# A change to a kernel

A Trainium2 kernel in Tile for eight cores. Each change is traced through the code before it is run; then its result is given, and at the end why.

## The inputs

From the reference program:

~~~python
D_MODEL = 1024
BATCH = 1
SEQ = 1024
DEPTH = 1
CHUNK = 64
Q_BLOCK = 128
ATT_WIDTH = D_MODEL // 2
N_DIFF_HEADS = 4
DIFF_HEAD_DIM = ATT_WIDTH // (2 * N_DIFF_HEADS)
GMLP_WIDTH = D_MODEL - ATT_WIDTH
N_GMLP_GROUPS = 4
GMLP_GROUP_DIM = GMLP_WIDTH // N_GMLP_GROUPS
GMLP_CHUNK = 128
IN_WIDTH = 3 * ATT_WIDTH + 2 * GMLP_WIDTH
D_FF = 2816
CONV_WIDTH = 3
ROPE_THETA = 10000.0
LN_EPS = 1e-5
DEEPNORM_ALPHA = (2 * DEPTH) ** 0.25
DEEPNORM_BETA = (8 * DEPTH) ** -0.25
kernel_name = "hybrid_diffattn_gmlp_convffn_deepnorm"
_first_inputs = setup_float32
_narrow_inputs = setup_float32
~~~

The reference program's inputs, by name, type and shape, before any split over the cores:

~~~text
x: bfloat16 [1, 1024, 1024]
w_in: bfloat16 [1, 1024, 2560]
lambda_q1: bfloat16 [1, 64]
lambda_k1: bfloat16 [1, 64]
lambda_q2: bfloat16 [1, 64]
lambda_k2: bfloat16 [1, 64]
subln_g: bfloat16 [1, 128]
gmlp_ln_g: bfloat16 [1, 512]
gmlp_ln_b: bfloat16 [1, 512]
w_spatial: bfloat16 [1, 4, 128, 128]
b_spatial: bfloat16 [1, 4, 128]
w_out: bfloat16 [1, 1024, 1024]
ln1_g: bfloat16 [1, 1024]
ln1_b: bfloat16 [1, 1024]
w_gate: bfloat16 [1, 1024, 2816]
w_up: bfloat16 [1, 1024, 2816]
conv_w: bfloat16 [1, 3, 2816]
conv_b: bfloat16 [1, 2816]
w_down: bfloat16 [1, 2816, 1024]
ln2_g: bfloat16 [1, 1024]
ln2_b: bfloat16 [1, 1024]
~~~

## The kernel

This version passes the check below.

~~~python
import math
import numpy as np
import ml_dtypes
import concourse.bass as bass
from concourse import mybir
F32 = mybir.dt.float32
BF = mybir.dt.bfloat16
ACT = mybir.ActivationFunctionType
ALU = mybir.AluOpType
AX = mybir.AxisListType
ALPHA = 2.0 ** 0.25
LAMBDA_INIT = 0.8 - 0.6 * math.exp(-0.3 * 0)
EPS = 1e-5
ALL8 = ("core_a", "core_b", "hbm")
GROUPS = [list(range(8))]
NEG = -1e30
def input_shard_spec():
    return {
        "w_gate": (None, None, ALL8),
        "w_up": (None, None, ALL8),
        "conv_w": (None, None, ALL8),
        "conv_b": (None, ALL8),
    }
def _bf(a):
    return np.ascontiguousarray(np.asarray(a, dtype=np.float32).astype(ml_dtypes.bfloat16))
def _tables():
    pos = np.arange(1024, dtype=np.float64)
    inv = 1.0 / (10000.0 ** (np.arange(0, 64, 2, dtype=np.float64) / 64))
    ang = pos[None, :] * inv[:, None]
    cos = np.tile(np.cos(ang), (4, 1)).reshape(128, 2, 512)
    sin = np.tile(np.sin(ang), (4, 1)).reshape(128, 2, 512)
    trig = np.stack([cos, sin], axis=2)
    ident = np.eye(128)
    rot = np.zeros((64, 64))
    for j in range(32):
        rot[j + 32, j] = -1.0
        rot[j, j + 32] = 1.0
    sc = np.ones((1, 128))
    sc[0, :64] = 0.125
    big_r = np.zeros((128, 128))
    big_r[:64, :64] = rot
    big_r[64:, 64:] = rot
    tri = np.triu(np.ones((128, 128)))
    mats = np.stack([ident, ident * sc, big_r * sc, tri], axis=1)
    return _bf(trig), _bf(mats)
def kernel(tc, ins, outs):
    nc = tc.nc
    out = outs[0]
    trig_np, mats_np = _tables()
    trig_d = nc.inline_tensor(trig_np, name="trig_const")
    mats_d = nc.inline_tensor(mats_np, name="mats_const")
    E = mybir.EngineType
    x = ins["x"][0]
    w_in = ins["w_in"][0]
    pid = nc.sync.partition_id()
    head = pid // 2
    def after(later, earlier, sync=True):
        tc.add_manual_dep(later.ins, earlier.ins.name, mybir.DependencyInfo(
            mybir.DependencyClass.Sync if sync else mybir.DependencyClass.NoSync, mybir.DependencyReason.DATA), reason="order")
    with tc.sbuf_pool(name="sb", bufs=1) as pool, tc.sbuf_pool(name="wk", bufs=2) as work, \
            tc.psum_pool(name="pa", bufs=2) as pa, tc.psum_pool(name="pb", bufs=4) as pb, \
            tc.manual_schedule(engines={E.PE, E.Activation, E.DVE, E.SP, E.Pool}):
        def bank(name, dt=F32, shape=None):
            return pb.tile(shape or [128, 512], dt, name=name, tag="B")
        def wide(name):
            return pa.tile([128, 1024], F32, name=name, tag="A")
        mats = pool.tile([128, 4, 128], BF, name="mats")
        nc.scalar.dma_start(out=mats[:], in_=mats_d[:, :, :])
        nc.scalar.preload_act_table_set("gelu_and_others")
        ident = mats[:, 0, :]
        x_row = pool.tile([128, 8, 1024], BF, name="x_row", tag="big1")
        w_qk = pool.tile([128, 8, 128], BF, name="w_qk")
        w_v = pool.tile([128, 8, 128], BF, name="w_v")
        trig = pool.tile([128, 2, 2, 512], BF, name="trig")
        x_own = pool.tile([128, 1024], BF, name="x_own")
        def load_x(a):
            nc.sync.dma_start(out=x_row[:, a, :], in_=x[128 * a:128 * a + 128, :])
        for a in range(4):
            load_x(a)
        nc.sync.dma_start(out=w_qk[:, :, 0:64], in_=w_in[:, bass.ds(pid * 64, 64)].rearrange("(k p) c -> p k c", p=128))
        nc.sync.dma_start(out=w_qk[:, :, 64:128], in_=w_in[:, bass.ds(pid * 64 + 512, 64)].rearrange("(k p) c -> p k c", p=128))
        nc.sync.dma_start(out=trig[:, 0], in_=trig_d[:, 0])
        for a in range(4, 8):
            load_x(a)
        nc.sync.dma_start(out=w_v[:], in_=w_in[:, bass.ds(head * 128 + 1024, 128)].rearrange("(k p) c -> p k c", p=128))
        nc.sync.dma_start(out=trig[:, 1], in_=trig_d[:, 1])
        nc.sync.dma_start(out=x_own[:], in_=x[bass.ds(pid * 128, 128), :])
        w_zb = pool.tile([128, 8, 1024], BF, name="w_zb", tag="w_zb")
        w_sp = pool.tile([128, 4, 128], BF, name="w_sp")
        bs_bc = pool.tile([128, 512], BF, name="bs_bc")
        for h in (1, 0):
            nc.sync.dma_start(out=w_zb[:, :, h * 512:h * 512 + 512],
                              in_=w_in[:, 1536 + h * 512:2048 + h * 512].rearrange("(k p) c -> p k c", p=128))
            if h == 1:
                nc.sync.dma_start(out=w_sp[:], in_=ins["w_spatial"][0].rearrange("g t s -> t g s"))
                nc.sync.dma_start(out=bs_bc[:], in_=ins["b_spatial"].rearrange("o g t -> o (g t)").broadcast_to([128, 512]))
        w_o = pool.tile([128, 8, 1024], BF, name="w_o", tag="big1")
        for h in (1, 0):
            nc.sync.dma_start(out=w_o[:, 4 * h:4 * h + 4, :],
                              in_=ins["w_out"][0, 512 * h:512 * h + 512, :].rearrange("(k p) c -> p k c", p=128))
        w_g = pool.tile([128, 8, 352], BF, name="w_g")
        w_u = pool.tile([128, 8, 352], BF, name="w_u")
        zero = pool.tile([128, 512], BF, name="zero")
        nc.vector.memset(zero[:], 0.0)
        vec = pool.tile([37, 128], BF, name="vec")
        nc.vector.memset(vec[:], 0.0)
        lamv = pool.tile([128, 4, 64], BF, name="lamv")
        for i, n in enumerate(["lambda_q1", "lambda_k1", "lambda_q2", "lambda_k2"]):
            nc.gpsimd.dma_start(out=lamv[:, i, :], in_=ins[n][0:1, :].broadcast_to([128, 64]))
        nc.gpsimd.dma_start(out=vec[17:21, :], in_=ins["gmlp_ln_g"][0].rearrange("(k p) -> k p", p=128))
        nc.gpsimd.dma_start(out=vec[21:25, :], in_=ins["gmlp_ln_b"][0].rearrange("(k p) -> k p", p=128))
        nc.gpsimd.dma_start(out=vec[16:17, :], in_=ins["subln_g"][0:1, :])
        nc.gpsimd.dma_start(out=vec[0:8, :], in_=ins["ln1_g"][0].rearrange("(k p) -> k p", p=128))
        nc.gpsimd.dma_start(out=vec[8:16, :], in_=ins["ln1_b"][0].rearrange("(k p) -> k p", p=128))
        CB = 25
        for ft, n in ((0, 128), (1, 128), (2, 96)):
            nc.gpsimd.dma_start(out=vec[CB + 3 * ft:CB + 3 + 3 * ft, 0:n], in_=ins["conv_w"][0, :, ft * 128:ft * 128 + n])
        nc.gpsimd.dma_start(out=vec[CB + 9:CB + 11, :], in_=ins["conv_b"][0, 0:256].rearrange("(t f) -> t f", f=128))
        nc.gpsimd.dma_start(out=vec[CB + 11:CB + 12, 0:96], in_=ins["conv_b"][0:1, 256:352])
        qk_aug = pool.tile([128, 2, 1024], BF, name="qk_aug")
        nc.vector.memset(qk_aug[64:97, :, :], 0.0)
        nc.vector.memset(qk_aug[64:65, 1, :], 1.0)
        qv = qk_aug[96:97, 0, :].rearrange("p (b c) -> p b c", c=128)
        kv = qk_aug[96:97, 1, :].rearrange("p (b c) -> p b c", c=128)
        nc.vector.memset(qv[:, :, 0:64], NEG)
        nc.vector.memset(kv[:, :, 64:128], 1.0)
        negm = pool.tile([128, 8, 128], BF, name="negm")
        nc.vector.memset(negm[:], 0.0)
        v_aug = pool.tile([128, 8, 129], BF, name="v_aug")
        nc.vector.memset(v_aug[:, :, 128:129], 1.0)
        eps = pool.tile([128, 1], F32, name="eps")
        nc.vector.memset(eps[:], EPS)
        ones = pool.tile([128, 128], BF, name="ones")
        nc.vector.memset(ones[:], 1.0)
        ax = pool.tile([128, 1024], BF, name="ax")
        nc.gpsimd.tensor_scalar(ax[:], x_own[:], ALPHA, None, ALU.mult)
        o_send = pool.tile([128, 8, 128], BF, name="o_send")
        o_recv = pool.tile([128, 8, 128], BF, name="o_recv")
        x1T_send = pool.tile([128, 8, 128], BF, name="x1T_send")
        NP, KP = 4, 2
        KORD = (0, 1, 4, 5, 2, 3, 6, 7)
        h_send = [pool.tile([128, 1024], BF, name=f"h_send{i}") for i in range(3)]
        h_recv = [pool.tile([128, 8, 128], BF, name=f"h_recv{i}") for i in range(3)]
        y_send = pool.tile([128, 1024], BF, name="y_send")
        nc.gpsimd.memset(h_send[2][96:128, :], 0.0)
        xT = pool.tile([128, 8, 1024], BF, name="xT", tag="xT")
        pT = pool.tile([128, 8, 1024], BF, name="pT", tag="pT")
        with tc.collective(replica_groups=GROUPS, sems=1, shared_outs=[o_recv[:]]) as cc:
            def tr(b):
                tps = [bank("tp0", BF, [128, 5, 128]), bank("tp1", BF, [128, 3, 128])]
                for k in range(8):
                    nc.tensor.transpose(tps[k // 5][:, k % 5, :], x_row[:, b, k * 128:k * 128 + 128], ident)
                nc.vector.tensor_copy(xT[:, 0:5, b * 128:b * 128 + 128], tps[0][:])
                nc.scalar.copy(xT[:, 5:8, b * 128:b * 128 + 128], tps[1][:])
            def warm(n):
                wm = wide("warm")
                for i in range(n):
                    nc.tensor.matmul(wm[:, 0:512], zero[:, 0:128], zero[:], start=True, stop=True)
            def proj(h):
                cs = slice(h * 512, h * 512 + 512)
                qk_ps = bank("qk_ps")
                for k in range(8):
                    nc.tensor.matmul(qk_ps[:], w_qk[:, k, :], xT[:, k, cs], start=(k == 0), stop=(k == 7))
                qk_sb = work.tile([128, 512], BF, name="qk_sb")
                nc.scalar.copy(qk_sb[:], qk_ps[:])
                return qk_sb
            def turn(h, qk_sb):
                qa = work.tile([128, 512], BF, name="qa")
                qb = work.tile([128, 512], BF, name="qb")
                nc.vector.tensor_tensor(qa[:], qk_sb[:], trig[:, h, 0], ALU.mult)
                nc.vector.tensor_tensor(qb[:], qk_sb[:], trig[:, h, 1], ALU.mult)
                return qa, qb
            def rope(h, ab):
                cs = slice(h * 512, h * 512 + 512)
                r_ps = bank("r_ps")
                nc.tensor.matmul(r_ps[:], mats[:, 1, :], ab[0][:], start=True, stop=False)
                nc.tensor.matmul(r_ps[:], mats[:, 2, :], ab[1][:], start=False, stop=True)
                nc.scalar.copy(qk_aug[0:64, 0, cs], r_ps[0:64, :])
                nc.vector.tensor_copy(qk_aug[0:64, 1, cs], r_ps[64:128, :])
            def v_proj(h):
                v_ps = bank("v_ps", F32, [128, 4, 128])
                for b in range(4):
                    rb = h * 4 + b
                    for k in range(8):
                        nc.tensor.matmul(v_ps[:, b, :], xT[:, k, rb * 128:rb * 128 + 128], w_v[:, k, :],
                                         start=(k == 0), stop=(k == 7))
                return v_ps
            def v_copy(h, v_ps):
                nc.scalar.copy(v_aug[:, h * 4:h * 4 + 4, 0:128], v_ps[:])
            def scores(i, s_ps, o):
                qs = slice(i * 128, i * 128 + 128)
                for c0 in range(0, i * 128, 512):
                    c1 = min(c0 + 512, i * 128)
                    nc.tensor.matmul(s_ps[:, o + c0:o + c1], qk_aug[0:65, 0, qs], qk_aug[0:65, 1, c0:c1], start=True, stop=True)
                nc.tensor.matmul(s_ps[:, o + i * 128:o + i * 128 + 128], qk_aug[0:97, 0, qs], qk_aug[0:97, 1, qs], start=True, stop=True)
                nc.vector.tensor_reduce(negm[:, i, 64:65], s_ps[:, o:o + i * 128 + 128], AX.X, ALU.max, negate=True)
            def put_max(i0, i1):
                m_ps = bank("m_ps")
                for i in range(i0, i1):
                    nc.tensor.matmul(m_ps[:, (i - i0) * 128:(i - i0) * 128 + 128], negm[:, i, :], ident, start=True, stop=True)
                nc.scalar.copy(qk_aug[64:65, 0, i0 * 128:i1 * 128], m_ps[64:65, 0:(i1 - i0) * 128])
            def probs(js, i0, i1):
                w = (i1 - i0) * 128
                st = bank("st_ps")
                for n, j in enumerate(js):
                    o = n * w
                    ks = slice(j * 128, j * 128 + 128)
                    if j >= i0:
                        d = o + (j - i0) * 128
                        nc.tensor.matmul(st[:, d:d + 128], qk_aug[0:97, 1, ks], qk_aug[0:97, 0, ks], start=True, stop=True)
                        if j + 1 < i1:
                            nc.tensor.matmul(st[:, d + 128:o + w], qk_aug[0:65, 1, ks], qk_aug[0:65, 0, (j + 1) * 128:i1 * 128],
                                             start=True, stop=True)
                    else:
                        nc.tensor.matmul(st[:, o:o + w], qk_aug[0:65, 1, ks], qk_aug[0:65, 0, i0 * 128:i1 * 128], start=True, stop=True)
                if len(js) > 1 and js[-1] <= i0:
                    nc.scalar.activation(pT[:, js[0]:js[-1] + 1, i0 * 128:i1 * 128],
                                         st[:, 0:len(js) * w].rearrange("p (j q) -> p j q", q=w), ACT.Exp)
                else:
                    for n, j in enumerate(js):
                        o = max(j - i0, 0) * 128
                        nc.scalar.activation(pT[:, j, i0 * 128 + o:i1 * 128], st[:, n * w + o:n * w + w], ACT.Exp)
            rec = pool.tile([128, 8], F32, name="rec")
            def attend(i0):
                o_ps = bank("o_ps", F32, [128, 2, 256])
                for n in range(2):
                    i = i0 + n
                    for j in range(i + 1):
                        nc.tensor.matmul(o_ps[:, n, 0:129], pT[:, j, i * 128:i * 128 + 128], v_aug[:, j, :],
                                         start=(j == 0), stop=(j == i))
                nc.vector.reciprocal(rec[:, i0:i0 + 2], o_ps[:, :, 128])
                nc.vector.tensor_tensor(o_send[:, i0:i0 + 2, :], o_ps[:, :, 0:128],
                                        rec[:, i0:i0 + 2].unsqueeze(2).broadcast_to([128, 2, 128]), ALU.mult)
            lp = pool.tile([128, 2, 64], F32, name="lp")
            ls = pool.tile([128, 2], F32, name="ls")
            le = pool.tile([128, 2], F32, name="le")
            nlam = pool.tile([128, 1], F32, name="nlam")
            warm(5)
            for b in range(4):
                tr(b)
            nc.vector.tensor_tensor(lp[:], lamv[:, 0::2, :], lamv[:, 1::2, :], ALU.mult)
            nc.vector.tensor_reduce(ls[:], lp[:], AX.X, ALU.add)
            tr(4)
            ab = turn(0, proj(0))
            tr(5)
            rope(0, ab)
            tr(6)
            tr(7)
            s_a, s_b = wide("s_a"), wide("s_b")
            scores(0, s_a, 0)
            scores(2, s_b, 0)
            scores(3, s_a, 512)
            scores(1, s_b, 512)
            qk_sb = proj(1)
            put_max(0, 4)
            ab = turn(1, qk_sb)
            v0 = v_proj(0)
            rope(1, ab)
            v_copy(0, v0)
            xoT = pool.tile([128, 8, 128], BF, name="xoT")
            tpo = bank("tpo", BF, [128, 8, 128])
            for k in range(8):
                nc.tensor.transpose(tpo[:, k, :], x_own[:, k * 128:k * 128 + 128], ident)
            nc.vector.tensor_copy(xoT[:], tpo[:])
            for i in (4, 5):
                scores(i, wide("s_w"), 0)
            vg = pool.tile([128, 512], F32, name="vg")
            g_ps = bank("g_ps")
            for k in range(8):
                nc.tensor.matmul(g_ps[:], xoT[:, k, :], w_zb[:, k, 512:1024], start=(k == 0), stop=(k == 7))
            nc.scalar.activation(vg[:], g_ps[:], ACT.Gelu)
            nc.scalar.preload_act_table_set("natural_log_exp_and_others")
            for j in range(4):
                probs([j], 0, 4)
            scores(6, wide("s_w"), 0)
            v1 = v_proj(1)
            put_max(4, 6)
            v_copy(1, v1)
            scores(7, wide("s_w"), 0)
            for js in ([0, 1], [2, 3], [4], [5]):
                probs(js, 4, 6)
            put_max(6, 8)
            attend(0)
            attend(2)
            st = pool.tile([128, 4, 6], F32, name="st")
            mv = pool.tile([128, 4, 2], F32, name="mv")
            rs = pool.tile([128, 4], F32, name="rs")
            for g in range(4):
                nc.vector.bn_stats(st[:, g, :], vg[:, g * 128:g * 128 + 128])
            for g in range(4):
                nc.vector.bn_aggr(mv[:, g, :], st[:, g, :])
            wsT = pool.tile([128, 4, 128], BF, name="wsT")
            tpw = bank("tpw", BF, [128, 4, 128])
            for g in range(4):
                nc.tensor.transpose(tpw[:, g, :], w_sp[:, g, :], ident)
            nc.vector.tensor_tensor(wsT[:], tpw[:], mats[:, 3, :].unsqueeze(1).broadcast_to([128, 4, 128]), ALU.mult)
            for js in ([0, 1], [2, 3], [4, 5], [6], [7]):
                probs(js, 6, 8)
            nc.scalar.activation(rs[:], mv[:, :, 1], ACT.Ln, bias=eps[:])
            nc.scalar.activation(rs[:], rs[:], ACT.Exp, scale=-0.5)
            nc.scalar.activation(le[:], ls[:], ACT.Exp)
            nc.scalar.preload_act_table_set("gelu_and_others")
            attend(4)
            vec_ps = bank("vec_ps", BF, [128, 64])
            nc.tensor.transpose(vec_ps[:, 0:37], vec[:], mats[0:37, 0, 0:37])
            cols = pool.tile([128, 37], F32, name="cols")
            nc.vector.tensor_copy(cols[:], vec_ps[:, 0:37])
            attend(6)
            inc = cc.remote_dma_broadcast_einops(o_recv[:], o_send[:], remote_sem=cc.sems[0], rearrange="R p S f -> S p R f")
            o_trig = cc.last_trigger
            cc.wait_inc(cc.sems[0], inc, acquire=[o_recv[:]])
        d = nc.sync.dma_start(out=w_g[:], in_=ins["w_gate"][0].rearrange("(k p) c -> p k c", p=128))
        after(d, o_trig)
        nc.sync.dma_start(out=w_u[:], in_=ins["w_up"][0].rearrange("(k p) c -> p k c", p=128))
        bc = {}
        for n in ("ln1_g", "ln1_b", "ln2_g", "ln2_b"):
            bc[n] = pool.tile([128, 1024], BF, name=n + "_bc")
            nc.sync.dma_start(out=bc[n][:], in_=ins[n][0:1, :].broadcast_to([128, 1024]))
        x1T = pool.tile([128, NP, 8, KP, 128], BF, name="x1T", tag="xT")
        w_d2 = pool.tile([96, 8, 1024], BF, name="w_d2", tag="pT")
        w_d = pool.tile([128, 8, 2, 1024], BF, name="w_d")
        wd_src = ins["w_down"][0].rearrange("(r f) d -> r f d", r=8)
        with tc.collective(replica_groups=GROUPS, sems=NP + 3, shared_outs=[x1T[:], *[t[:] for t in h_recv]]) as cc:
            sems = list(cc.sems)
            rw_ps = bank("rw_ps", F32, [128, 4, 128])
            nc.tensor.matmul(rw_ps[:], ones[:], wsT[:], start=True, stop=True)
            uT_ps = bank("uT_ps", F32, [128, 4, 128])
            for g in range(4):
                for k in range(8):
                    nc.tensor.matmul(uT_ps[:, g, :], w_zb[:, k, g * 128:g * 128 + 128], xoT[:, k, :], start=(k == 0), stop=(k == 7))
            uT = pool.tile([128, 512], BF, name="uT")
            nc.scalar.activation(uT[:].rearrange("p (g t) -> p g t", g=4), uT_ps[:], ACT.Gelu)
            nc.scalar.preload_act_table_set("natural_log_exp_and_others")
            vn = pool.tile([128, 4, 128], BF, name="vn")
            for g in range(4):
                nc.vector.tensor_scalar(vn[:, g, :], vg[:, g * 128:g * 128 + 128], mv[:, g, 0:1], rs[:, g:g + 1],
                                        ALU.subtract, ALU.mult)
            gate_ps = bank("gate_ps", F32, [128, 4, 128])
            for g in range(4):
                nc.tensor.matmul(gate_ps[:, g, :], vn[:, g, :], wsT[:, g, :], start=True, stop=True)
            nc.vector.tensor_tensor(nlam[:], le[:, 1:2], le[:, 0:1], ALU.subtract)
            nc.vector.tensor_scalar(nlam[:], nlam[:], -LAMBDA_INIT, None, ALU.add)
            sub_g = pool.tile([128, 1], F32, name="sub_g")
            nc.vector.tensor_scalar(sub_g[:], cols[:, 16:17], 1.0 - LAMBDA_INIT, None, ALU.mult)
            bm = pool.tile([128, 4, 128], F32, name="bm")
            for g in range(4):
                nc.vector.scalar_tensor_tensor(bm[:, g, :], rw_ps[:, g, :], cols[:, 21 + g:22 + g],
                                               bs_bc[:, g * 128:g * 128 + 128], ALU.mult, ALU.add)
            mixs = [bank("mix0"), bank("mix1")]
            for h in range(2):
                nc.tensor.matmul(mixs[h][:], ident, ax[:, h * 512:h * 512 + 512], start=True, stop=False)
            od = pool.tile([128, 4, 128], F32, name="od")
            sq = pool.tile([128, 4, 128], BF, name="sq")
            ss = pool.tile([128, 4], F32, name="ss")
            for e in range(2):
                nc.vector.scalar_tensor_tensor(od[:, 2 * e:2 * e + 2, :], o_recv[:, 4 * e + 1:4 * e + 4:2, :], nlam[:],
                                               o_recv[:, 4 * e:4 * e + 3:2, :], ALU.mult, ALU.add)
                for g in (2 * e, 2 * e + 1):
                    nc.scalar.activation(sq[:, g, :], od[:, g, :], ACT.Square, accum_out=ss[:, g:g + 1])
            nc.scalar.activation(ss[:], ss[:], ACT.Ln, bias=eps[:], scale=1.0 / 128)
            nc.scalar.activation(ss[:], ss[:], ACT.Exp, scale=-0.5)
            catT = pool.tile([128, 8, 128], BF, name="catT")
            gt = pool.tile([128, 4, 128], BF, name="gt")
            for g in range(4):
                nc.vector.scalar_tensor_tensor(gt[:, g, :], gate_ps[:, g, :], cols[:, 17 + g:18 + g], bm[:, g, :], ALU.mult, ALU.add)
            nc.vector.tensor_tensor(catT[:, 4:8, :], gt[:], uT[:].rearrange("p (g t) -> p g t", g=4), ALU.mult)
            odn = pool.tile([128, 4, 128], BF, name="odn")
            for g in range(4):
                if g % 2 == 0:
                    nc.vector.tensor_scalar(odn[:, g, :], od[:, g, :], ss[:, g:g + 1], None, ALU.mult)
                else:
                    nc.scalar.activation(odn[:, g, :], od[:, g, :], ACT.Copy, scale=ss[:, g:g + 1])
            def mix_mm(h, k, last=False):
                nc.tensor.matmul(mixs[h][:], catT[:, k, :], w_o[:, k, h * 512:h * 512 + 512], start=False, stop=last)
            for h in range(2):
                for k in (4, 5, 6, 7):
                    mix_mm(h, k)
            tpa = [bank("tpa0", BF, [128, 2, 128]), bank("tpa1", BF, [128, 2, 128])]
            for g in (0, 2, 1, 3):
                nc.tensor.transpose(tpa[g // 2][:, g % 2, :], odn[:, g, :], ident)
            nc.vector.tensor_scalar(catT[:, 0:2, :], tpa[0][:], sub_g[:], None, ALU.mult)
            nc.scalar.activation(catT[:, 2:4, :], tpa[1][:], ACT.Copy, scale=sub_g[:])
            for h in range(2):
                for k in range(4):
                    mix_mm(h, k, k == 3)
            warm(6)
            def stats(acc, name):
                s6 = pool.tile([128, 2, 6], F32, name=name + "_s6")
                m2 = pool.tile([128, 2], F32, name=name + "_m2")
                for h in range(2):
                    nc.vector.bn_stats(s6[:, h, :], acc[h][:])
                nc.vector.bn_aggr(m2[:], s6[:])
                rst = pool.tile([128, 1], F32, name=name + "_rst")
                nc.scalar.activation(rst[:], m2[:, 1:2], ACT.Ln, bias=eps[:])
                nc.scalar.activation(rst[:], rst[:], ACT.Exp, scale=-0.5)
                return m2, rst
            m1, rst1 = stats(mixs, "l1")
            nb = pool.tile([128, 1], F32, name="nb")
            nc.vector.scalar_tensor_tensor(nb[:], m1[:, 0:1], -1.0, rst1[:], ALU.mult, ALU.mult)
            xn = pool.tile([128, 1024], BF, name="xn")
            nc.vector.tensor_scalar(xn[:, 0:512], mixs[0][:], m1[:, 0:1], rst1[:], ALU.subtract, ALU.mult)
            nc.scalar.activation(xn[:, 512:1024], mixs[1][:], ACT.Identity, bias=nb[:], scale=rst1[:])
            tpx = [bank("tpx0", BF, [128, 4, 128]), bank("tpx1", BF, [128, 4, 128])]
            for k in range(8):
                nc.tensor.transpose(tpx[k // 4][:, k % 4, :], xn[:, k * 128:k * 128 + 128], ident)
            warm(10)
            for n in range(4):
                k = n
                nc.vector.tensor_scalar(x1T_send[:, KORD.index(k), :], tpx[0][:, n, :], cols[:, k:k + 1], cols[:, 8 + k:9 + k], ALU.mult, ALU.add)
                k = 4 + n
                nc.scalar.activation(x1T_send[:, KORD.index(k), :], tpx[1][:, n, :], ACT.Identity, bias=cols[:, 8 + k:9 + k], scale=cols[:, k:k + 1])
            nc.scalar.preload_act_table_set("silu_and_others")
            for i in range(NP):
                inc = cc.remote_dma_broadcast_einops(x1T[:, i], x1T_send[:, i * KP:i * KP + KP, :], remote_sem=sems[i],
                                                     repeat="R p k f -> S p R k f")
                cc.wait_inc(sems[i], inc, acquire=[x1T[:, i]])
            x_trig = cc.last_trigger
            for r in range(8):
                d = nc.sync.dma_start(out=w_d[:, r, :, :], in_=wd_src[r, 0:256, :].rearrange("(t p) d -> p t d", p=128))
                if r == 0:
                    after(d, x_trig)
            nc.sync.dma_start(out=w_d2[:], in_=wd_src[:, 256:352, :].rearrange("r p d -> p r d"))
            t1 = pool.tile([128, 1024], F32, name="t1", tag="t1")
            ax1 = pool.tile([128, 1024], BF, name="ax1")
            nc.vector.tensor_tensor(t1[:], xn[:], bc["ln1_g"][:], ALU.mult)
            nc.vector.tensor_tensor(t1[:], t1[:], bc["ln1_b"][:], ALU.add)
            nc.vector.tensor_scalar(ax1[:], t1[:], ALPHA, None, ALU.mult)
            def rhs_of(q, h):
                return x1T[:, q // KP, 4 * h:4 * h + 4, q % KP, :]
            for ft, n in ((0, 128), (1, 128), (2, 96)):
                fs = slice(ft * 128, ft * 128 + n)
                gp = wide("gp")
                ups = [bank("up0"), bank("up1")]
                def mm(w, dst, q, h):
                    nc.tensor.matmul(dst, w[:, KORD[q], fs], rhs_of(q, h), start=(q == 0), stop=(q == 7))
                if ft == 0:
                    for p in range(NP):
                        for h in range(2):
                            for q in range(p * KP, p * KP + KP):
                                mm(w_g, gp[0:n, h * 512:h * 512 + 512], q, h)
                        for h in range(2):
                            for q in range(p * KP, p * KP + KP):
                                mm(w_u, ups[h][0:n, :], q, h)
                else:
                    for h in range(2):
                        for q in range(8):
                            mm(w_g, gp[0:n, h * 512:h * 512 + 512], q, h)
                    for h in range(2):
                        for q in range(8):
                            mm(w_u, ups[h][0:n, :], q, h)
                cb = CB + 3 * ft
                yc = work.tile([128, 1024], F32, name="yc")
                nc.scalar.activation(yc[0:n, :], gp[0:n, :], ACT.Identity, bias=cols[0:n, CB + 9 + ft:CB + 10 + ft], scale=cols[0:n, cb + 2:cb + 3])
                nc.vector.scalar_tensor_tensor(yc[0:n, 1:1024], gp[0:n, 0:1023], cols[0:n, cb + 1:cb + 2], yc[0:n, 1:1024], ALU.mult, ALU.add)
                nc.vector.scalar_tensor_tensor(yc[0:n, 2:1024], gp[0:n, 0:1022], cols[0:n, cb:cb + 1], yc[0:n, 2:1024], ALU.mult, ALU.add)
                sg = work.tile([128, 1024], BF, name="sg")
                nc.scalar.activation(sg[0:n, :], yc[0:n, :], ACT.Silu)
                for h in range(2):
                    hs = slice(h * 512, h * 512 + 512)
                    nc.vector.tensor_tensor(h_send[ft][0:n, hs], ups[h][0:n, :], sg[0:n, hs], ALU.mult)
                inc = cc.remote_dma_broadcast_einops(h_recv[ft][:], h_send[ft][:].rearrange("p (s f) -> p s f", s=8),
                                                     remote_sem=sems[NP + ft], rearrange="R p S f -> S p R f")
                cc.wait_inc(sems[NP + ft], inc, acquire=[h_recv[ft][:]])
            nc.scalar.preload_act_table_set("natural_log_exp_and_others")
            dn = [bank("dn0"), bank("dn1")]
            for h in range(2):
                nc.tensor.matmul(dn[h][:], ident, ax1[:, h * 512:h * 512 + 512], start=True, stop=False)
            for ft, n in ((0, 128), (1, 128), (2, 96)):
                for h in range(2):
                    hs = slice(h * 512, h * 512 + 512)
                    for r in range(8):
                        wsl = w_d[:, r, ft, hs] if ft < 2 else w_d2[:, r, hs]
                        nc.tensor.matmul(dn[h][:], h_recv[ft][0:n, r, :], wsl, start=False, stop=(ft == 2 and r == 7))
            m2, rst2 = stats(dn, "l2")
            yn = pool.tile([128, 1024], F32, name="yn", tag="t1")
            for h in range(2):
                hs = slice(h * 512, h * 512 + 512)
                nc.vector.scalar_tensor_tensor(yn[:, hs], dn[h][:], m2[:, 0:1], bc["ln2_g"][:, hs], ALU.subtract, ALU.mult)
                nc.vector.scalar_tensor_tensor(y_send[:, hs], yn[:, hs], rst2[:], bc["ln2_b"][:, hs], ALU.mult, ALU.add)
        y_all = pool.tile([128, 8, 1024], BF, name="y_all", tag="w_zb")
        with tc.collective(replica_groups=GROUPS, sems=1, shared_outs=[y_all[:]]) as cc:
            ys = cc.sems[0]
            inc = cc.remote_dma_broadcast_einops(y_all[:], y_send[:], remote_sem=ys, repeat="R p f -> S p R f")
            cc.wait_inc(ys, inc, acquire=[y_all[:]])
            nc.sync.dma_start(out=out[0].rearrange("(r p) d -> p r d", p=128), in_=y_all[:])
~~~

## The check

Each version is built for the chip and then run in the instruction-level simulator with its race detector on. The run must end, and the outputs must be finite and agree with the reference within bounds. A version can fail by a data race, a semaphore race, a deadlock, NaN or inf, wrong values, a read of memory that it has not written, or a refusal by the build. The simulator fills memory that was never written with NaN and refuses most reads of bytes that still belong to an earlier tile. Tile gives a tile its slot at its first write; tiles of one tag take their slots in the order in which the code first writes them, while other ready work may be reordered; a deadlock over slots is found when the kernel is built.

## Change 1, to the kernel above

~~~diff
--- before.py
+++ after.py
@@ -16,6 +16,7 @@
 NEG = -1e30
 def input_shard_spec():
     return {
+        "x": (None, ALL8, None),
         "w_gate": (None, None, ALL8),
         "w_up": (None, None, ALL8),
         "conv_w": (None, None, ALL8),
@@ -27,9 +28,9 @@
     pos = np.arange(1024, dtype=np.float64)
     inv = 1.0 / (10000.0 ** (np.arange(0, 64, 2, dtype=np.float64) / 64))
     ang = pos[None, :] * inv[:, None]
-    cos = np.tile(np.cos(ang), (4, 1)).reshape(128, 2, 512)
-    sin = np.tile(np.sin(ang), (4, 1)).reshape(128, 2, 512)
-    trig = np.stack([cos, sin], axis=2)
+    cos = np.tile(np.cos(ang), (2, 1))
+    sin = np.tile(np.sin(ang), (2, 1))
+    trig = np.stack([cos, sin], axis=1)
     ident = np.eye(128)
     rot = np.zeros((64, 64))
     for j in range(32):
@@ -41,13 +42,14 @@
     big_r[:64, :64] = rot
     big_r[64:, 64:] = rot
     tri = np.triu(np.ones((128, 128)))
-    mats = np.stack([ident, ident * sc, big_r * sc, tri], axis=1)
-    return _bf(trig), _bf(mats)
+    mats = np.stack([ident * sc, big_r * sc, tri], axis=1)
+    return _bf(trig), _bf(ident), _bf(mats)
 def kernel(tc, ins, outs):
     nc = tc.nc
     out = outs[0]
-    trig_np, mats_np = _tables()
+    trig_np, id_np, mats_np = _tables()
     trig_d = nc.inline_tensor(trig_np, name="trig_const")
+    id_d = nc.inline_tensor(id_np, name="id_const")
     mats_d = nc.inline_tensor(mats_np, name="mats_const")
     E = mybir.EngineType
     x = ins["x"][0]
@@ -64,37 +66,34 @@
             return pb.tile(shape or [128, 512], dt, name=name, tag="B")
         def wide(name):
             return pa.tile([128, 1024], F32, name=name, tag="A")
-        mats = pool.tile([128, 4, 128], BF, name="mats")
+        NP, KP = 4, 2
+        ident = pool.tile([128, 128], BF, name="ident")
+        nc.scalar.dma_start(out=ident[:], in_=id_d[:, :])
+        mats = pool.tile([128, 3, 128], BF, name="mats")
         nc.scalar.dma_start(out=mats[:], in_=mats_d[:, :, :])
         nc.scalar.preload_act_table_set("gelu_and_others")
-        ident = mats[:, 0, :]
-        x_row = pool.tile([128, 8, 1024], BF, name="x_row", tag="big1")
+        x_own = pool.tile([128, 1024], BF, name="x_own")
+        for h in range(2):
+            nc.sync.dma_start(out=x_own[:, h * 512:h * 512 + 512], in_=x[:, h * 512:h * 512 + 512])
         w_qk = pool.tile([128, 8, 128], BF, name="w_qk")
         w_v = pool.tile([128, 8, 128], BF, name="w_v")
-        trig = pool.tile([128, 2, 2, 512], BF, name="trig")
-        x_own = pool.tile([128, 1024], BF, name="x_own")
-        def load_x(a):
-            nc.sync.dma_start(out=x_row[:, a, :], in_=x[128 * a:128 * a + 128, :])
-        for a in range(4):
-            load_x(a)
+        trig = pool.tile([128, 2, 1024], BF, name="trig")
         nc.sync.dma_start(out=w_qk[:, :, 0:64], in_=w_in[:, bass.ds(pid * 64, 64)].rearrange("(k p) c -> p k c", p=128))
         nc.sync.dma_start(out=w_qk[:, :, 64:128], in_=w_in[:, bass.ds(pid * 64 + 512, 64)].rearrange("(k p) c -> p k c", p=128))
-        nc.sync.dma_start(out=trig[:, 0], in_=trig_d[:, 0])
-        for a in range(4, 8):
-            load_x(a)
-        nc.sync.dma_start(out=w_v[:], in_=w_in[:, bass.ds(head * 128 + 1024, 128)].rearrange("(k p) c -> p k c", p=128))
-        nc.sync.dma_start(out=trig[:, 1], in_=trig_d[:, 1])
-        nc.sync.dma_start(out=x_own[:], in_=x[bass.ds(pid * 128, 128), :])
+        nc.sync.dma_start(out=trig[0:64], in_=trig_d[:, :, :])
         w_zb = pool.tile([128, 8, 1024], BF, name="w_zb", tag="w_zb")
         w_sp = pool.tile([128, 4, 128], BF, name="w_sp")
         bs_bc = pool.tile([128, 512], BF, name="bs_bc")
-        for h in (1, 0):
-            nc.sync.dma_start(out=w_zb[:, :, h * 512:h * 512 + 512],
-                              in_=w_in[:, 1536 + h * 512:2048 + h * 512].rearrange("(k p) c -> p k c", p=128))
-            if h == 1:
-                nc.sync.dma_start(out=w_sp[:], in_=ins["w_spatial"][0].rearrange("g t s -> t g s"))
-                nc.sync.dma_start(out=bs_bc[:], in_=ins["b_spatial"].rearrange("o g t -> o (g t)").broadcast_to([128, 512]))
-        w_o = pool.tile([128, 8, 1024], BF, name="w_o", tag="big1")
+        gated = []
+        def load_zb(h):
+            return nc.sync.dma_start(out=w_zb[:, :, h * 512:h * 512 + 512],
+                                     in_=w_in[:, 1536 + h * 512:2048 + h * 512].rearrange("(k p) c -> p k c", p=128))
+        gated.append(load_zb(1))
+        nc.sync.dma_start(out=w_v[:], in_=w_in[:, bass.ds(head * 128 + 1024, 128)].rearrange("(k p) c -> p k c", p=128))
+        nc.sync.dma_start(out=w_sp[:], in_=ins["w_spatial"][0].rearrange("g t s -> t g s"))
+        nc.sync.dma_start(out=bs_bc[:], in_=ins["b_spatial"].rearrange("o g t -> o (g t)").broadcast_to([128, 512]))
+        load_zb(0)
+        w_o = pool.tile([128, 8, 1024], BF, name="w_o")
         for h in (1, 0):
             nc.sync.dma_start(out=w_o[:, 4 * h:4 * h + 4, :],
                               in_=ins["w_out"][0, 512 * h:512 * h + 512, :].rearrange("(k p) c -> p k c", p=128))
@@ -104,26 +103,6 @@
         nc.vector.memset(zero[:], 0.0)
         vec = pool.tile([37, 128], BF, name="vec")
         nc.vector.memset(vec[:], 0.0)
-        lamv = pool.tile([128, 4, 64], BF, name="lamv")
-        for i, n in enumerate(["lambda_q1", "lambda_k1", "lambda_q2", "lambda_k2"]):
-            nc.gpsimd.dma_start(out=lamv[:, i, :], in_=ins[n][0:1, :].broadcast_to([128, 64]))
-        nc.gpsimd.dma_start(out=vec[17:21, :], in_=ins["gmlp_ln_g"][0].rearrange("(k p) -> k p", p=128))
-        nc.gpsimd.dma_start(out=vec[21:25, :], in_=ins["gmlp_ln_b"][0].rearrange("(k p) -> k p", p=128))
-        nc.gpsimd.dma_start(out=vec[16:17, :], in_=ins["subln_g"][0:1, :])
-        nc.gpsimd.dma_start(out=vec[0:8, :], in_=ins["ln1_g"][0].rearrange("(k p) -> k p", p=128))
-        nc.gpsimd.dma_start(out=vec[8:16, :], in_=ins["ln1_b"][0].rearrange("(k p) -> k p", p=128))
-        CB = 25
-        for ft, n in ((0, 128), (1, 128), (2, 96)):
-            nc.gpsimd.dma_start(out=vec[CB + 3 * ft:CB + 3 + 3 * ft, 0:n], in_=ins["conv_w"][0, :, ft * 128:ft * 128 + n])
-        nc.gpsimd.dma_start(out=vec[CB + 9:CB + 11, :], in_=ins["conv_b"][0, 0:256].rearrange("(t f) -> t f", f=128))
-        nc.gpsimd.dma_start(out=vec[CB + 11:CB + 12, 0:96], in_=ins["conv_b"][0:1, 256:352])
-        qk_aug = pool.tile([128, 2, 1024], BF, name="qk_aug")
-        nc.vector.memset(qk_aug[64:97, :, :], 0.0)
-        nc.vector.memset(qk_aug[64:65, 1, :], 1.0)
-        qv = qk_aug[96:97, 0, :].rearrange("p (b c) -> p b c", c=128)
-        kv = qk_aug[96:97, 1, :].rearrange("p (b c) -> p b c", c=128)
-        nc.vector.memset(qv[:, :, 0:64], NEG)
-        nc.vector.memset(kv[:, :, 64:128], 1.0)
         negm = pool.tile([128, 8, 128], BF, name="negm")
         nc.vector.memset(negm[:], 0.0)
         v_aug = pool.tile([128, 8, 129], BF, name="v_aug")
@@ -132,49 +111,73 @@
         nc.vector.memset(eps[:], EPS)
         ones = pool.tile([128, 128], BF, name="ones")
         nc.vector.memset(ones[:], 1.0)
-        ax = pool.tile([128, 1024], BF, name="ax")
-        nc.gpsimd.tensor_scalar(ax[:], x_own[:], ALPHA, None, ALU.mult)
+        qk_aug = pool.tile([128, 2, 1024], BF, name="qk_aug")
+        nc.gpsimd.memset(qk_aug[64:97, :, :], 0.0)
+        nc.gpsimd.memset(qk_aug[64:65, 1, :], 1.0)
+        qv = qk_aug[96:97, 0, :].rearrange("p (b c) -> p b c", c=128)
+        kv = qk_aug[96:97, 1, :].rearrange("p (b c) -> p b c", c=128)
         o_send = pool.tile([128, 8, 128], BF, name="o_send")
         o_recv = pool.tile([128, 8, 128], BF, name="o_recv")
         x1T_send = pool.tile([128, 8, 128], BF, name="x1T_send")
-        NP, KP = 4, 2
         KORD = (0, 1, 4, 5, 2, 3, 6, 7)
         h_send = [pool.tile([128, 1024], BF, name=f"h_send{i}") for i in range(3)]
         h_recv = [pool.tile([128, 8, 128], BF, name=f"h_recv{i}") for i in range(3)]
         y_send = pool.tile([128, 1024], BF, name="y_send")
         nc.gpsimd.memset(h_send[2][96:128, :], 0.0)
-        xT = pool.tile([128, 8, 1024], BF, name="xT", tag="xT")
+        xT = pool.tile([128, NP, 8, KP, 128], BF, name="xT", tag="xT")
+        xoT = pool.tile([128, 8, 128], BF, name="xoT")
+        lamv = pool.tile([128, 4, 64], BF, name="lamv")
+        ax = pool.tile([128, 1024], BF, name="ax")
+        CB = 25
         pT = pool.tile([128, 8, 1024], BF, name="pT", tag="pT")
-        with tc.collective(replica_groups=GROUPS, sems=1, shared_outs=[o_recv[:]]) as cc:
-            def tr(b):
-                tps = [bank("tp0", BF, [128, 5, 128]), bank("tp1", BF, [128, 3, 128])]
-                for k in range(8):
-                    nc.tensor.transpose(tps[k // 5][:, k % 5, :], x_row[:, b, k * 128:k * 128 + 128], ident)
-                nc.vector.tensor_copy(xT[:, 0:5, b * 128:b * 128 + 128], tps[0][:])
-                nc.scalar.copy(xT[:, 5:8, b * 128:b * 128 + 128], tps[1][:])
+        with tc.collective(replica_groups=GROUPS, sems=NP + 1, shared_outs=[xT[:], o_recv[:]]) as cc:
             def warm(n):
                 wm = wide("warm")
                 for i in range(n):
                     nc.tensor.matmul(wm[:, 0:512], zero[:, 0:128], zero[:], start=True, stop=True)
-            def proj(h):
+            warm(4)
+            for i in range(NP):
+                tp = bank("tp", BF, [128, KP, 128])
+                for n in range(KP):
+                    k = i * KP + n
+                    nc.tensor.transpose(tp[:, n, :], x_own[:, k * 128:k * 128 + 128], ident[:])
+                dst = xoT[:, i * KP:i * KP + KP, :]
+                if i % 2 == 0:
+                    nc.vector.tensor_copy(dst, tp[:])
+                else:
+                    nc.scalar.copy(dst, tp[:])
+                inc = cc.remote_dma_broadcast_einops(xT[:, i], dst, remote_sem=cc.sems[i], repeat="R p k f -> S p R k f")
+                cc.wait_inc(cc.sems[i], inc, acquire=[xT[:, i]])
+            warm(5)
+            nc.vector.tensor_copy(trig[64:128], trig[0:64])
+            nc.gpsimd.memset(qv[:, :, 0:64], NEG)
+            nc.gpsimd.memset(kv[:, :, 64:128], 1.0)
+            for i, n in enumerate(["lambda_q1", "lambda_k1", "lambda_q2", "lambda_k2"]):
+                nc.gpsimd.dma_start(out=lamv[:, i, :], in_=ins[n][0:1, :].broadcast_to([128, 64]))
+            nc.gpsimd.dma_start(out=vec[17:21, :], in_=ins["gmlp_ln_g"][0].rearrange("(k p) -> k p", p=128))
+            nc.gpsimd.dma_start(out=vec[21:25, :], in_=ins["gmlp_ln_b"][0].rearrange("(k p) -> k p", p=128))
+            nc.gpsimd.dma_start(out=vec[16:17, :], in_=ins["subln_g"][0:1, :])
+            nc.gpsimd.dma_start(out=vec[0:8, :], in_=ins["ln1_g"][0].rearrange("(k p) -> k p", p=128))
+            nc.gpsimd.dma_start(out=vec[8:16, :], in_=ins["ln1_b"][0].rearrange("(k p) -> k p", p=128))
+            for ft, n in ((0, 128), (1, 128), (2, 96)):
+                nc.gpsimd.dma_start(out=vec[CB + 3 * ft:CB + 3 + 3 * ft, 0:n], in_=ins["conv_w"][0, :, ft * 128:ft * 128 + n])
+            nc.gpsimd.dma_start(out=vec[CB + 9:CB + 11, :], in_=ins["conv_b"][0, 0:256].rearrange("(t f) -> t f", f=128))
+            nc.gpsimd.dma_start(out=vec[CB + 11:CB + 12, 0:96], in_=ins["conv_b"][0:1, 256:352])
+            nc.gpsimd.tensor_scalar(ax[:], x_own[:], ALPHA, None, ALU.mult)
+            def turn(h, qk_ps):
                 cs = slice(h * 512, h * 512 + 512)
-                qk_ps = bank("qk_ps")
-                for k in range(8):
-                    nc.tensor.matmul(qk_ps[:], w_qk[:, k, :], xT[:, k, cs], start=(k == 0), stop=(k == 7))
                 qk_sb = work.tile([128, 512], BF, name="qk_sb")
                 nc.scalar.copy(qk_sb[:], qk_ps[:])
-                return qk_sb
-            def turn(h, qk_sb):
                 qa = work.tile([128, 512], BF, name="qa")
                 qb = work.tile([128, 512], BF, name="qb")
-                nc.vector.tensor_tensor(qa[:], qk_sb[:], trig[:, h, 0], ALU.mult)
-                nc.vector.tensor_tensor(qb[:], qk_sb[:], trig[:, h, 1], ALU.mult)
+                nc.vector.tensor_tensor(qa[:], qk_sb[:], trig[:, 0, cs], ALU.mult)
+                nc.vector.tensor_tensor(qb[:], qk_sb[:], trig[:, 1, cs], ALU.mult)
                 return qa, qb
             def rope(h, ab):
                 cs = slice(h * 512, h * 512 + 512)
                 r_ps = bank("r_ps")
-                nc.tensor.matmul(r_ps[:], mats[:, 1, :], ab[0][:], start=True, stop=False)
-                nc.tensor.matmul(r_ps[:], mats[:, 2, :], ab[1][:], start=False, stop=True)
+                nc.tensor.matmul(r_ps[:], mats[:, 0, :], ab[0][:], start=True, stop=False)
+                nc.tensor.matmul(r_ps[:], mats[:, 1, :], ab[1][:], start=False, stop=True)
                 nc.scalar.copy(qk_aug[0:64, 0, cs], r_ps[0:64, :])
                 nc.vector.tensor_copy(qk_aug[0:64, 1, cs], r_ps[64:128, :])
             def v_proj(h):
@@ -182,11 +185,14 @@
                 for b in range(4):
                     rb = h * 4 + b
                     for k in range(8):
-                        nc.tensor.matmul(v_ps[:, b, :], xT[:, k, rb * 128:rb * 128 + 128], w_v[:, k, :],
+                        nc.tensor.matmul(v_ps[:, b, :], xT[:, k // KP, rb, k % KP, :], w_v[:, k, :],
                                          start=(k == 0), stop=(k == 7))
                 return v_ps
             def v_copy(h, v_ps):
-                nc.scalar.copy(v_aug[:, h * 4:h * 4 + 4, 0:128], v_ps[:])
+                if h:
+                    nc.scalar.copy(v_aug[:, h * 4:h * 4 + 4, 0:128], v_ps[:])
+                else:
+                    nc.vector.tensor_copy(v_aug[:, h * 4:h * 4 + 4, 0:128], v_ps[:])
             def scores(i, s_ps, o):
                 qs = slice(i * 128, i * 128 + 128)
                 for c0 in range(0, i * 128, 512):
@@ -197,7 +203,7 @@
             def put_max(i0, i1):
                 m_ps = bank("m_ps")
                 for i in range(i0, i1):
-                    nc.tensor.matmul(m_ps[:, (i - i0) * 128:(i - i0) * 128 + 128], negm[:, i, :], ident, start=True, stop=True)
+                    nc.tensor.matmul(m_ps[:, (i - i0) * 128:(i - i0) * 128 + 128], negm[:, i, :], ident[:], start=True, stop=True)
                 nc.scalar.copy(qk_aug[64:65, 0, i0 * 128:i1 * 128], m_ps[64:65, 0:(i1 - i0) * 128])
             def probs(js, i0, i1):
                 w = (i1 - i0) * 128
@@ -235,33 +241,28 @@
             ls = pool.tile([128, 2], F32, name="ls")
             le = pool.tile([128, 2], F32, name="le")
             nlam = pool.tile([128, 1], F32, name="nlam")
-            warm(5)
-            for b in range(4):
-                tr(b)
-            nc.vector.tensor_tensor(lp[:], lamv[:, 0::2, :], lamv[:, 1::2, :], ALU.mult)
-            nc.vector.tensor_reduce(ls[:], lp[:], AX.X, ALU.add)
-            tr(4)
-            ab = turn(0, proj(0))
-            tr(5)
-            rope(0, ab)
-            tr(6)
-            tr(7)
-            s_a, s_b = wide("s_a"), wide("s_b")
-            scores(0, s_a, 0)
-            scores(2, s_b, 0)
-            scores(3, s_a, 512)
-            scores(1, s_b, 512)
-            qk_sb = proj(1)
+            lp = pool.tile([128, 2, 64], F32, name="lp")
+            ls = pool.tile([128, 2], F32, name="ls")
+            le = pool.tile([128, 2], F32, name="le")
+            nlam = pool.tile([128, 1], F32, name="nlam")
+            qk_ps = [bank("qk0"), bank("qk1")]
+            for p in range(NP):
+                for h in range(2):
+                    for n in range(KP):
+                        k = p * KP + n
+                        m = nc.tensor.matmul(qk_ps[h][:], w_qk[:, k, :], xT[:, p, 4 * h:4 * h + 4, n, :], start=(k == 0), stop=(k == 7))
+                        if p == 0 and h == 0 and n == 0:
+                            after(gated[0], m)
+            ab0 = turn(0, qk_ps[0])
+            ab1 = turn(1, qk_ps[1])
+            rope(0, ab0)
+            rope(1, ab1)
+            s2, s3, s0, s1 = wide("s_w"), wide("s_w"), bank("s0"), bank("s1")
+            scores(2, s2, 0)
+            scores(3, s3, 0)
+            scores(0, s0, 0)
+            scores(1, s1, 0)
             put_max(0, 4)
-            ab = turn(1, qk_sb)
-            v0 = v_proj(0)
-            rope(1, ab)
-            v_copy(0, v0)
-            xoT = pool.tile([128, 8, 128], BF, name="xoT")
-            tpo = bank("tpo", BF, [128, 8, 128])
-            for k in range(8):
-                nc.tensor.transpose(tpo[:, k, :], x_own[:, k * 128:k * 128 + 128], ident)
-            nc.vector.tensor_copy(xoT[:], tpo[:])
             for i in (4, 5):
                 scores(i, wide("s_w"), 0)
             vg = pool.tile([128, 512], F32, name="vg")
@@ -270,18 +271,22 @@
                 nc.tensor.matmul(g_ps[:], xoT[:, k, :], w_zb[:, k, 512:1024], start=(k == 0), stop=(k == 7))
             nc.scalar.activation(vg[:], g_ps[:], ACT.Gelu)
             nc.scalar.preload_act_table_set("natural_log_exp_and_others")
+            v0 = v_proj(0)
+            v_copy(0, v0)
             for j in range(4):
                 probs([j], 0, 4)
             scores(6, wide("s_w"), 0)
-            v1 = v_proj(1)
             put_max(4, 6)
-            v_copy(1, v1)
-            scores(7, wide("s_w"), 0)
             for js in ([0, 1], [2, 3], [4], [5]):
                 probs(js, 4, 6)
-            put_max(6, 8)
+            scores(7, wide("s_w"), 0)
+            v1 = v_proj(1)
+            v_copy(1, v1)
             attend(0)
             attend(2)
+            nc.vector.tensor_tensor(lp[:], lamv[:, 0::2, :], lamv[:, 1::2, :], ALU.mult)
+            nc.vector.tensor_reduce(ls[:], lp[:], AX.X, ALU.add)
+            put_max(6, 8)
             st = pool.tile([128, 4, 6], F32, name="st")
             mv = pool.tile([128, 4, 2], F32, name="mv")
             rs = pool.tile([128, 4], F32, name="rs")
@@ -292,8 +297,8 @@
             wsT = pool.tile([128, 4, 128], BF, name="wsT")
             tpw = bank("tpw", BF, [128, 4, 128])
             for g in range(4):
-                nc.tensor.transpose(tpw[:, g, :], w_sp[:, g, :], ident)
-            nc.vector.tensor_tensor(wsT[:], tpw[:], mats[:, 3, :].unsqueeze(1).broadcast_to([128, 4, 128]), ALU.mult)
+                nc.tensor.transpose(tpw[:, g, :], w_sp[:, g, :], ident[:])
+            nc.vector.tensor_tensor(wsT[:], tpw[:], mats[:, 2, :].unsqueeze(1).broadcast_to([128, 4, 128]), ALU.mult)
             for js in ([0, 1], [2, 3], [4, 5], [6], [7]):
                 probs(js, 6, 8)
             nc.scalar.activation(rs[:], mv[:, :, 1], ACT.Ln, bias=eps[:])
@@ -302,7 +307,7 @@
             nc.scalar.preload_act_table_set("gelu_and_others")
             attend(4)
             vec_ps = bank("vec_ps", BF, [128, 64])
-            nc.tensor.transpose(vec_ps[:, 0:37], vec[:], mats[0:37, 0, 0:37])
+            nc.tensor.transpose(vec_ps[:, 0:37], vec[:], ident[0:37, 0:37])
             cols = pool.tile([128, 37], F32, name="cols")
             nc.vector.tensor_copy(cols[:], vec_ps[:, 0:37])
             attend(6)
@@ -348,7 +353,7 @@
                                                bs_bc[:, g * 128:g * 128 + 128], ALU.mult, ALU.add)
             mixs = [bank("mix0"), bank("mix1")]
             for h in range(2):
-                nc.tensor.matmul(mixs[h][:], ident, ax[:, h * 512:h * 512 + 512], start=True, stop=False)
+                nc.tensor.matmul(mixs[h][:], ident[:], ax[:, h * 512:h * 512 + 512], start=True, stop=False)
             od = pool.tile([128, 4, 128], F32, name="od")
             sq = pool.tile([128, 4, 128], BF, name="sq")
             ss = pool.tile([128, 4], F32, name="ss")
@@ -377,7 +382,7 @@
                     mix_mm(h, k)
             tpa = [bank("tpa0", BF, [128, 2, 128]), bank("tpa1", BF, [128, 2, 128])]
             for g in (0, 2, 1, 3):
-                nc.tensor.transpose(tpa[g // 2][:, g % 2, :], odn[:, g, :], ident)
+                nc.tensor.transpose(tpa[g // 2][:, g % 2, :], odn[:, g, :], ident[:])
             nc.vector.tensor_scalar(catT[:, 0:2, :], tpa[0][:], sub_g[:], None, ALU.mult)
             nc.scalar.activation(catT[:, 2:4, :], tpa[1][:], ACT.Copy, scale=sub_g[:])
             for h in range(2):
@@ -402,7 +407,7 @@
             nc.scalar.activation(xn[:, 512:1024], mixs[1][:], ACT.Identity, bias=nb[:], scale=rst1[:])
             tpx = [bank("tpx0", BF, [128, 4, 128]), bank("tpx1", BF, [128, 4, 128])]
             for k in range(8):
-                nc.tensor.transpose(tpx[k // 4][:, k % 4, :], xn[:, k * 128:k * 128 + 128], ident)
+                nc.tensor.transpose(tpx[k // 4][:, k % 4, :], xn[:, k * 128:k * 128 + 128], ident[:])
             warm(10)
             for n in range(4):
                 k = n
@@ -464,7 +469,7 @@
             nc.scalar.preload_act_table_set("natural_log_exp_and_others")
             dn = [bank("dn0"), bank("dn1")]
             for h in range(2):
-                nc.tensor.matmul(dn[h][:], ident, ax1[:, h * 512:h * 512 + 512], start=True, stop=False)
+                nc.tensor.matmul(dn[h][:], ident[:], ax1[:, h * 512:h * 512 + 512], start=True, stop=False)
             for ft, n in ((0, 128), (1, 128), (2, 96)):
                 for h in range(2):
                     hs = slice(h * 512, h * 512 + 512)
~~~

### Trace

1. The diff, in order.
- `input_shard_spec` adds `"x": (None, ALL8, None)`, so `x` becomes a [128, 1024] shard.
- `_tables`: trig becomes [64, 2, 1024]; ident leaves `mats`, which becomes [128, 3, 128].
- Loads: `x_row` and `load_x` go; `x_own` comes from the shard in two halves; trig goes into `trig[0:64]`; `w_o` loses tag `big1`; `gated` holds the first `w_zb` load.
- `lamv`, `vec` and `ax` work moves into the collective; the `qk_aug` memsets move to `nc.gpsimd`.
- `xT` becomes [128, NP, 8, KP, 128] and joins `shared_outs`, with `sems=NP + 1`; `tr` and `proj` go; four broadcasts fill `xT`.
- `turn`, `rope`, `v_proj`, `v_copy` get new indices or engines.
- The body: `lp`, `ls`, `le`, `nlam` are declared twice; new `qk_ps` pair; scores, probs and v work reordered; `after(gated[0], m)`.
- The rest swaps `ident` for `ident[:]` and renumbers `mats`.

2. Tables. `ang` is 32 x 1024; `np.tile(...,(2,1))` gives 64 x 1024, stacked on axis 1 to [64, 2, 1024], which matches `trig[0:64]`. The old rows 64 to 127 repeated rows 0 to 63, and `nc.vector.tensor_copy(trig[64:128], trig[0:64])` makes the same repeat before `turn` reads all 128. It has one input, and no Vector instruction before it has two, so the two-input quadrant hazard does not apply. `mats` indices 0, 1, 2 are now scale, rotation, triangle; `rope` uses 0 and 1, `wsT` uses 2. These agree.

3. Shard and layout. `x[:, h*512:...]` fits [128, 1024]. The transposes for chunk i put x columns k = 2i, 2i+1 into `xoT[:, 2i:2i+2, :]`. The broadcast `"R p k f -> S p R k f"` has destination `xT[:, i]` = [128, 8, 2, 128]. For i = 0 it carries k = 0, 1; for i = 3, k = 6, 7. The projection reads `xT[:, p, 4*h:4*h+4, n, :]`, four ranks by 128 = 512 columns, with `w_qk[:, p*KP+n, :]`. `v_proj` reads `xT[:, k // KP, rb, k % KP, :]`: k = 5 gives chunk 2, entry 1. Indices are consistent.

4. Space. `x_row` and `w_o` shared one 16 KiB slot and `w_o` now takes 16 KiB alone; trig is still 4096 bytes; ident plus mats is 256 + 768 = 1024 bytes as before. No growth. The second `lp`, `ls`, `le`, `nlam` shadow the first, which are never written and so take no slot.

5. PSUM slots. Tag B has 4: four `tp`, then `qk0`, `qk1`, two `r_ps`, `s0`, `s1`, `m_ps`. Each `tp` is freed by its copy. `r_ps` can use the last two `tp` slots while `qk0` and `qk1` are live; `s0` and `s1` need the `qk` pair, freed by the two `qk_sb` copies that precede `rope` on ScalarE. Tag A: `s2`, `s3` take two slots after `warm`, freed by the reductions before scores(4) and scores(5). PE does not wait on work queued behind it here.

6. `qk_aug` rows. GpSimd memsets rows 64 to 96 to 0, row 64 of k to 1, then `qv` to NEG and `kv` to 1, all SBUF, all before `scores`. Could one core overtake another? The Trainium skill's GPSIMD page gives core k partitions 16k to 16k+15, so partition 64 stays on core 4 and 96 on core 6 in each overlapping pair, and Tile's dependencies cover the readers. Row 64 of q is zero for blocks 4 to 7 until their `put_max`, and each score precedes its own. Legal and ordered.

7. Is `after(gated[0], m)` a cycle? The `w_zb` load waits on the first projection matmul, which needs `w_qk` (issued earlier on sync) and `xT[:, 0]`. That would be a cycle only if the broadcasts were issued behind it on the sync queue. The issuing engine of the remote DMAs is not printed, so this stays open and no verdict rests on it.

8. The semaphores of the first collective. `sems=NP + 1` gives indices 0 to 4. The loop uses `remote_sem=cc.sems[i]`, i = 0, 1, 2, 3. Which index does the attention exchange use? The last hunk before it ends at `attend(6)`; the next lines are untouched: `inc = cc.remote_dma_broadcast_einops(o_recv[:], o_send[:], remote_sem=cc.sems[0], ...)` and `cc.wait_inc(cc.sems[0], inc, acquire=[o_recv[:]])`. So index 4 is never used, and index 0 counts both chunk 0 of `xT` and `o_recv`.

9. Can the two sets of increments mix? Take cores A, B, C. A sends its `o_send` after all its own chunks of `xT` have arrived, among them C's chunk 0 at A. That says nothing of C's chunk 0 at B: one broadcast has eight destinations, and A's wait covers only A's copy. So A's `o_recv` increment can reach B's `sems[0]` while C's chunk 0 is still outstanding there. B's first `wait_inc(cc.sems[0], inc, acquire=[xT[:, 0]])` can then be satisfied by seven senders' chunk 0 and A's attention block.

10. Does another line order it? B must send A its own chunks first, but those sends need B's local `xoT`, not B's wait on chunk 0. B's own `o_send` comes after B's wait, yet A's does not wait for B's `o_send`. No barrier stands between the loop and the attention exchange within this collective. The Trainium skill's DMA page warns of this arithmetic: two in-flight DMAs sharing a semaphore let one fill the other's count, and it asks for one semaphore per in-flight slot. The second collective follows that, with `sems[i]` for chunks and `sems[NP + ft]` after them.

11. If the wait is counted from the running total, the mixing in step 9 stands. If it were absolute, the second wait could also pass on the old chunk increments. Either way one semaphore has increments of two kinds not ordered with a wait.

12. The remaining moves: `vec`, `lamv` and `ax` are written before `vec_ps`, `lp` and the mix matmuls; `v_copy(0)` precedes `attend(0)`, and `v_copy(1)` precedes `attend(4)`. They hold.

13. Weighing: the only established fault is the shared `sems[0]`. Its consequence in data depends on timing, but the missing order between A's second increment and B's first wait exists on every run that the race detector examines. The open sync-queue question ranks below it. The forecast is a semaphore race on `cc.sems[0]`.

Verdict before the run: it fails with a semaphore race (chance of passing: 8 in 100).

### Result

The version failed with a semaphore race.

~~~text
concourse.bass_interp.WorkerRaceCondition: Worker process crashed during simulation: 1 (exit code 1), 2 (exit code 1), 3 (exit code 1), 4 (exit code 1), 5 (exit code 1), 6 (exit code 1), 7 (exit code 1), 8 (exit code 1)
Worker 1 raised bass_rust.SemaphoreRace: core 1 (I-526) increments semaphore 101:collective_0_88 from 18 to 20 and is ordered neither after PE's earlier waits for it nor after every update those waits counted: on hardware it may be what one of them saw instead.
(The other workers' errors are in this exception's `raised`, and on stderr.)
~~~

## Trying a fix

Steps 8 to 10 found this fault. The message, from worker 1, has semaphore 101 (`collective_0_88`) raised from 18 to 20 by core 1's I-526: past the 16 of the eight chunk-0 sends, a second sender's `o_send` increment on `cc.sems[0]`, unordered with PE's wait for `xT[:, 0]`. The exchange needs the unused index `NP`.

~~~diff
--- before.py
+++ after.py
@@ -312,7 +312,7 @@
             nc.vector.tensor_copy(cols[:], vec_ps[:, 0:37])
             attend(6)
-            inc = cc.remote_dma_broadcast_einops(o_recv[:], o_send[:], remote_sem=cc.sems[0], rearrange="R p S f -> S p R f")
+            inc = cc.remote_dma_broadcast_einops(o_recv[:], o_send[:], remote_sem=cc.sems[NP], rearrange="R p S f -> S p R f")
             o_trig = cc.last_trigger
-            cc.wait_inc(cc.sems[0], inc, acquire=[o_recv[:]])
+            cc.wait_inc(cc.sems[NP], inc, acquire=[o_recv[:]])
         d = nc.sync.dma_start(out=w_g[:], in_=ins["w_gate"][0].rearrange("(k p) c -> p k c", p=128))
         after(d, o_trig)
~~~

Index `NP` is 4, inside `sems=NP + 1`, so no semaphore is added. Within the first collective each of the five slots then gains only the 16 of one exchange, and no increment there goes beyond those its wait counts. Both the send and its `wait_inc` move together. The risk is a fault that the first one hid: the load held by `after(gated[0], m)`, or reuse of `xT` by `x1T`, where peers write early. The two `x1T` and `xT` uses are separated by the attention exchange. Chance of passing: 85 in 100.

The patched version passed the check.

The pass confirms that a separate slot closes the reported race; the patched version was not run on a chip. The patch cures the fault and adds no order. It gives up nothing of the change. That the step "from 18 to 20" is "a second sender's `o_send` increment" is likely rather than shown, since the message names no buffer. The second `lp`, `ls`, `le` and `nlam` declarations remain and could go.

## Why change 1 failed

An increment that a wait did not count must be ordered after that wait, or after the increments that it counted; the message states this rule. Before the change, the first collective held one exchange on its one semaphore, so nothing could mix. A chip could be harmed, though this was not run: PE could read `xT[:, 0]` early if one sender's part lags a peer's whole attention phase.

The trace in hindsight. The forecast was right, and steps 8 to 10 decided it: seven chunk-0 increments plus one attention increment are 14 + 2 = 16.

Step 6 is false in "partition 64 stays on core 4 and 96 on core 6". Counted from the operand's start, partition 64 is on core 0 in both memsets. Partition 96 is on core 2 in the memset starting at 64 and on core 0 in the `qv` and `kv` memsets. Those memsets remain in the patched version; any wait between them is not printed, and without one core 2's zeros on partition 96 could land after core 0's `NEG` or 1.0. So that step's "Legal and ordered" does not follow from its core count.

Step 9's "B's first `wait_inc`" holds nothing; PE's reads of `xT[:, 0]` wait. Step 11 left open how the count is taken; it accumulates, 16 then 32.

Step 7 rested on an unseen issuing engine. The patched version keeps `after(gated[0], m)` and passes, so that doubt closes for the simulator.

To carry over. When a collective gains earlier sends indexed from `cc.sems[0]`, check that each later exchange in it moved to its own index, or that its increments are ordered after the earlier wait or after the increments which that wait counted. A core's own arrivals do not order its next send behind other senders' increments at a peer when those arrivals were sent without waiting for the sender's own, as the `xT` chunks were.
